# A change to a kernel

A Trainium2 kernel in raw Bass for eight cores. Each change is traced through the code before it is run; then its result is given, and at the end why.

## The inputs

From the reference program:

~~~python
D_MODEL = 2048
BATCH = 4
SEQ = 2048
DEPTH = 1
DEC_BATCH = 128
DEC_SEQ = 8
N_META = 16
SSD_HEADS = 32
SSD_HEAD_DIM = 64
SSD_D_INNER = SSD_HEADS * SSD_HEAD_DIM
SSD_GROUPS = 2
SSD_STATE = 128
SSD_CONV = 4
SSD_CONV_DIM = SSD_D_INNER + 2 * SSD_GROUPS * SSD_STATE
ML_HEADS = 8
ML_QK_DIM = 128
ML_V_DIM = 256
ML_D_INNER = ML_HEADS * ML_V_DIM
MIX_WIDTH = SSD_D_INNER + ML_D_INNER
D_FF = 5632
FFN_CONV = 3
CHUNK = 128
EPS = 1e-6
IN_SIZES = [SSD_D_INNER,
            SSD_CONV_DIM,
            SSD_HEADS,
            ML_HEADS * ML_QK_DIM,
            ML_HEADS * ML_QK_DIM,
            ML_D_INNER,
            ML_HEADS,
            ML_HEADS,
            ML_D_INNER]
IN_COLS = int(sum(IN_SIZES))
IN_SPLITS = [int(s) for s in np.cumsum(IN_SIZES)[:-1]]
def setup_inputs(seed: int = 0) -> dict:
    key = jax.random.key(seed)
    ks = jax.random.split(key, 32)
    f32 = jnp.float32
    nrm = lambda kk, shape, s: jax.random.normal(kk, shape, f32) * s
    dt0 = jnp.exp(jax.random.uniform(ks[16], (DEPTH, SSD_HEADS), f32, math.log(1e-3), math.log(1e-1)))
    return {
        "x_prompt": nrm(ks[0], (BATCH, SEQ, D_MODEL), 1.0),
        "x_sample": nrm(ks[1], (DEC_BATCH, DEC_SEQ, D_MODEL), 1.0),
        "state_ssd_conv": nrm(ks[2], (DEPTH, DEC_BATCH, SSD_CONV - 1, SSD_CONV_DIM), 1.0),
        "state_ssd": nrm(ks[3], (DEPTH, DEC_BATCH, SSD_HEADS, SSD_HEAD_DIM, SSD_STATE), 0.1),
        "state_mlstm_C": nrm(ks[4], (DEPTH, DEC_BATCH, ML_HEADS, ML_QK_DIM, ML_V_DIM), 0.1),
        "state_mlstm_n": jnp.abs(nrm(ks[5], (DEPTH, DEC_BATCH, ML_HEADS, ML_QK_DIM), 0.5)),
        "state_mlstm_m": nrm(ks[6], (DEPTH, DEC_BATCH, ML_HEADS), 0.5),
        "state_ffn_conv": nrm(ks[7], (DEPTH, DEC_BATCH, FFN_CONV - 1, 2 * D_FF), 1.0),
        "meta_tokens": nrm(ks[8], (N_META, D_MODEL), 1.0),
        "norm1_w": 1.0 + nrm(ks[9], (DEPTH, D_MODEL), 0.02),
        "w_in": nrm(ks[10], (DEPTH, D_MODEL, IN_COLS), D_MODEL ** -0.5),
        "ssd_conv_w": nrm(ks[11], (DEPTH, SSD_CONV, SSD_CONV_DIM), SSD_CONV ** -0.5),
        "ssd_conv_b": nrm(ks[12], (DEPTH, SSD_CONV_DIM), 0.02),
        "ssd_dt_bias": dt0 + jnp.log(-jnp.expm1(-dt0)),
        "ssd_A_log": jnp.log(jax.random.uniform(ks[13], (DEPTH, SSD_HEADS), f32, 1.0, 16.0)),
        "ssd_D": 1.0 + nrm(ks[14], (DEPTH, SSD_HEADS), 0.02),
        "ssd_norm_w": 1.0 + nrm(ks[15], (DEPTH, SSD_D_INNER), 0.02),
        "ml_i_bias": nrm(ks[17], (DEPTH, ML_HEADS), 0.1) - 1.0,
        "ml_f_bias": jax.random.uniform(ks[18], (DEPTH, ML_HEADS), f32, 3.0, 6.0),
        "ml_norm_w": 1.0 + nrm(ks[19], (DEPTH, ML_D_INNER), 0.02),
        "w_out": nrm(ks[20], (DEPTH, MIX_WIDTH, D_MODEL), MIX_WIDTH ** -0.5),
        "norm2_w": 1.0 + nrm(ks[21], (DEPTH, D_MODEL), 0.02),
        "w_up": nrm(ks[22], (DEPTH, D_MODEL, 2 * D_FF), D_MODEL ** -0.5),
        "ffn_conv_w": nrm(ks[23], (DEPTH, FFN_CONV, 2 * D_FF), FFN_CONV ** -0.5),
        "ffn_conv_b": nrm(ks[24], (DEPTH, 2 * D_FF), 0.02),
        "w_down": nrm(ks[25], (DEPTH, D_FF, D_MODEL), D_FF ** -0.5),
        "final_norm_w": 1.0 + nrm(ks[26], (D_MODEL,), 0.02),
    }
~~~

## The kernel

This version passes the check below. Parts that the changes do not touch are left out, as marked.

~~~python
import contextlib
import numpy as np
import concourse.bass as bass
import concourse.mybir as mybir
from concourse.bass_utils import run_bass_kernel_spmd
F32 = mybir.dt.float32
BF16 = mybir.dt.bfloat16
AF = mybir.ActivationFunctionType
ALU = mybir.AluOpType
AX = mybir.AxisListType
D = 2048
KC = 16
# ... lines 13 to 15 left out
EPS = 1e-6
# ... lines 17 to 19 left out
CF, LF = 9, 114
# ... lines 21 to 26 left out
LT = [LF] * 9 + [128]
# ... lines 28 to 64 left out
for n_, (name_, _) in enumerate(UNITS):
# ... lines 66 to 69 left out
    def __init__(self, at, by=1):
        self.at = at
# ... lines 72 to 103 left out
    st = []
# ... lines 105 to 119 left out
ORDER = [9] + list(range(9))
PREVC = {c: p for p, c in zip(ORDER, ORDER[1:])}
# ... lines 122 to 125 left out
QKV_STEPS = merge([("qk", n, h) for n in range(QK_SEGS) for h in range(2)] + halves("v", 40), QKV_SIDE)
O_STEPS = merge(halves("o", 40),
                [("ml", 9), ("cl", 0), ("cl", 1), ("kt", 9), ("kq", 9, 0), ("kq", 9, 1), ("sn0",), ("mp", 0, 0), ("mp", 0, 1)] +
# ... lines 129 to 138 stand in the diff
def build_nc(at):
    nc = bass.Bass("TRN2", target_bir_lowering=False)
    def din(name, shape, dt=F32):
# ... lines 142 to 161 left out
    with es:
        es.enter_context(nc.allow_non_contiguous_dma(reason="small strided state layouts"))
        def sb(name, shape, dt=F32):
            return es.enter_context(nc.sbuf_tensor(name, list(shape), dt))
        PS = es.enter_context(nc.psum_tensor("ps", [128, 4096], F32))
        def bank(i, n=1):
            return PS[:, i * 512:(i + n) * 512]
        def bankb(i):
            return PS[:, i * 512:(i + 1) * 512].bitcast(BF16)
# ... lines 171 to 177 stand in the diff
        rden = sb("rden", [128, 4, 8]); rsm = sb("rsm", [128, 2])
        AB = 197120
        arena = sb("arena", [128, AB // 2], BF16)
        def vb(off, n):
            assert off % 4 == 0 and off + 2 * n <= AB, (off, n)
            return arena[:, off // 2:off // 2 + n]
# ... lines 184 to 188 left out
        sel2, selT = cf[:, CF_SEL:CF_SEL + 16], cf[0:16, CF_SELT:CF_SELT + 128]
        identb, neg0, neg2 = cb[:, CB_ID:CB_ID + 128], cb[:, CB_N0:CB_N0 + 128], cb[:, CB_N2:CB_N2 + 128]
        onesb, sel2b, sel3 = cb[:, CB_ONE:CB_ONE + 1], cb[:, CB_SEL2:CB_SEL2 + 16], cb[:, CB_SEL3:CB_SEL3 + 32]
# ... lines 192 to 202 left out
        GT0 = R3 + 46160
# ... lines 204 to 208 left out
        sk = vf(GT0 + 7040, 80).rearrange("p (c h) -> p c h", c=10)
        thr = vf(GT0 + 7360, 80).rearrange("p (c h) -> p c h", c=10)
        decm = vf(GT0 + 7680, 72).rearrange("p (c h) -> p c h", c=9)
# ... lines 212 to 214 left out
        Sst, Sb, Cst = vf(SB0, 2048), vb(SB0 + 8192, 2048), vf(SB0 + 12288, 2048)
        WK = SB0 + 20480
# ... lines 217 to 249 left out
        o_ = [WK]
        def f4(n):
            v = vf(o_[0], n)
            o_[0] += 4 * n
            return v
        def f2(n):
            v = vb(o_[0], n)
            o_[0] += 2 * n
            return v
# ... lines 259 to 269 left out
        o_[0] = zst_base
# ... lines 271 to 274 left out
        etmp = [f4(512) for _ in range(2)]
        dtmp = vf(et_off, 1024)
        MT = [f2(512) for _ in range(2)]
        zs = f4(2048)
        snw = f4(2048)
        ybf = xtail
        assert o_[0] <= END, (o_[0], END)
# ... lines 282 to 293 stand in the diff
        CSb2 = vf(o_[0], 2048)
        v_c = [f2(2048), v_c1]
        yml = f2(2048)
        ml_base = o_[0]
        mnw = f4(2048)
        ob = [f4(512) for _ in range(5)]
        qm = [vb(R3 + 36928 + 4608 + 2048 * i, 1024).rearrange("p (h t) -> p h t", h=8) for i in range(2)]
        CSb = [f4(2048), f4(2048), CSb2]
        ks = [vb(SB0 + 4096, 1024), vb(SB0 + 10240, 1024)]
        assert o_[0] <= END, (o_[0], END)
# ... lines 304 to 310 stand in the diff
        hm = [vf(R3 + 36928 + 4616 * j, T) for j in range(16)]
        sq2, acc2 = vf(R3 + 36928 + 4616 * 16, T), vf(R3 + 36928 + 4616 * 17, T)
        xn2 = ygM
        gT = vb(R3, 44 * TY).rearrange("p (k t) -> p k t", k=44)
# ... lines 315 to 326 left out
        s_pe = sem("pe_done"); s_act = sem("act_done"); s_dve = sem("dve_done"); s_pool = sem("pool_done")
# ... lines 328 to 344 left out
        n_SSi, n_SSo, n_CSi, n_CSo = ([[Count(at, 16) for _ in range(2)] for _ in range(3)] for _ in range(4))
        n_zst, n_ob = ([Count(at, 16) for _ in range(n)] for n in (4, 5))
        n_qk, n_og = ([Count(at, 16) for _ in range(2)] for _ in range(2))
        n_hm, n_hmo, n_h2 = ([Count(at, 16) for _ in range(4)] for _ in range(3))
        def h64(ap):
            return ap.rearrange("p (h q) -> p h q", q=64)
        def chunk(c):
# ... lines 352 to 357 stand in the diff
            return LX[i - 9], xnT[:, :, OX[i - 9]:OX[i - 9] + LX[i - 9]]
        def xin_v(i):
            L = nm_src(i)[0]
# ... lines 361 to 365 left out
        def pe_prog(e):
# ... lines 367 to 582 left out
            for st in QKV_STEPS:
# ... lines 584 to 615 left out
                elif st[0] == "bt":
                    c = st[1]
                    L, off, _, _ = chunk(c)
                    if c != 9:
# ... lines 620 to 623 left out
                        e.wait_ge(s_act, at["exp", PREVC[c], 7])
# ... lines 625 to 627 left out
                elif st[0] == "yi":
                    c, hf = st[1:]
                    L, off, _, _ = chunk(c)
                    if hf == 0:
                        e.wait_ge(s_dve, at["yadd", PREVC[c], 1])
# ... lines 633 to 639 left out
                elif st[0] == "b":
                    c, hq = st[1:]
                    L, off, neg, _ = chunk(c)
# ... lines 643 to 696 left out
            def kq(c, hf, b):
                L, _, _, _ = chunk(c)
# ... lines 699 to 701 left out
                m.then_inc(s_pe, pe("kq", c, hf))
            def kt(c):
# ... lines 704 to 706 left out
                m.then_inc(s_pe, pe("kt", c))
            for st in O_STEPS:
# ... lines 709 to 716 left out
                elif st[0] == "kt":
                    e.wait_ge(s_qk[1], at["qk_in", 9])
                    kt(9)
                elif st[0] == "kq":
                    kq(9, st[2], 2 + st[2])
# ... lines 722 to 734 stand in the diff
                    if i == 0:
                        e.wait_ge(s_dve, at["qmks", q])
                    if i % 2 == 0:
                        e.wait_ge(s_act, at["Cscs", q, hf])
                        for h in range(4 * hf, 4 * hf + 4):
                            e.matmul(bank(2 + h // 2)[:, (h % 2) * 256:(h % 2) * 256 + 256], lhsT=qm[q % 2][:, h, :], rhs=Csc[hf][:, (h % 4) * 256:(h % 4) * 256 + 256],
                                     start=False, stop=q == 15 and h % 2 == 1)
                            m = e.matmul(bank(6)[:, h:h + 1], lhsT=qm[q % 2][:, h, :], rhs=nscs[:, q, h:h + 1], start=False, stop=q == 15 and h == 7)
                        m.then_inc(s_pe, pe("nums", q, hf))
# ... lines 744 to 753 left out
            for st in P1_STEPS:
# ... lines 755 to 767 left out
                        m.then_inc(s_pe, pe("p1", n))
                        if sg == 2:
                            at["w_used", ("p", j)] = pe.n
# ... lines 771 to 792 stand in the diff
                    L = LT[c]
                    e.wait_ge(s_dve, at["WT", c, hf])
                    e.wait_ge(s_act, at["Csc", c, hf])
# ... lines 796 to 813 stand in the diff
                    L = LT[c]
                    if i:
                        e.wait_ge(s_dve, at["C_add", c, i - 1])
                    elif c:
# ... lines 818 to 824 stand in the diff
            e.wait_ge(s_dve, at["C_add", 8, 3])
            e.wait_ge(s_dve, at["yml", 8, 1])
            for j in range(16):
                if j >= 2:
                    e.wait_ge(s_dve, at["hm", j - 2])
                chan_block("p", 16 + j, 0, ygM, SEG_T, 3 * (j % 2), ("p2", j))
# ... lines 831 to 836 left out
            for j in range(44):
                for gv in range(2):
                    b0 = 3 * ((gv + 1) % 2)
# ... lines 840 to 848 left out
            for j in range(16):
                b0 = 3 * (j % 2)
                if j >= 2:
                    e.wait_ge(s_dve, at["h2", j - 2])
                for kc in range(44):
# ... lines 854 to 859 left out
                    if i % 16 == 15:
                        m.then_inc(s_pe, pe("w_used", ("dn", i // 16)))
# ... lines 862 to 868 left out
        def act_prog(e):
            def own():
                e.wait_ge(s_act, act.n)
            def nm_sq(i):
# ... lines 873 to 878 left out
                e.activation(out=sq_v(i), in_=xin_v(i), func=AF.Square).then_inc(s_act, act("nm_sq", i))
            def nm_rt(i):
# ... lines 881 to 885 left out
                e.activation(out=rbt[i % 2][:, 0:L], in_=bank(b)[:, 0:L], func=AF.Sqrt, bias=EPS).then_inc(s_act, act("nm_rt", i))
            def soft(tag, g, L, n):
# ... lines 888 to 890 left out
                e.activation(out=g["T1"][0:L, 0:n], in_=g["T1"][0:L, 0:n], func=AF.Ln, bias=1.0).then_inc(s_act, act("l1", tag))
# ... lines 892 to 903 left out
            for blk in range(19):
                if blk < 18:
# ... lines 906 to 909 left out
                    e.activation(out=cbufP[i][:, 3:3 + PT], in_=bank(3 * i, 3)[:, 0:PT], func=AF.Copy).then_inc(s_act, act("pconv_in", blk))
                    own()
                    e.activation(out=caccP[i][:, 0:PT], in_=cbufP[i][:, 3:3 + PT], func=AF.Identity, bias=cbi[:, blk:blk + 1], scale=cw[:, blk, 3:4]).then_inc(s_act, act("ptap", blk))
# ... lines 913 to 916 left out
            for st in PK_STEPS:
                if st[0] == "pxt":
# ... lines 919 to 922 left out
                    e.activation(out=x_tokp[0:LP, hf * 1024:hf * 1024 + 1024], in_=bankb(6)[0:LP, :], func=AF.Copy).then_inc(s_act, act("px_tok", c, hf))
                elif st[0] == "pbt":
# ... lines 925 to 928 left out
                    e.activation(out=B_tokp[0:LP, :], in_=bankb(6)[0:LP, 0:256], func=AF.Copy).then_inc(s_act, act("pB_tok", c))
            e.wait_ge(s_pe, at["psu", 8])
            e.wait_ge(s_dve, at["kst", 17])
            e.activation(out=Sst, in_=bank(2, 4), func=AF.Copy).then_inc(s_act, act())
            own()
            e.activation(out=Sb, in_=Sst, func=AF.Copy).then_inc(s_act, act("S_pre"))
            at["Sb", 0, 0] = at["Sb", 0, 1] = act.n
            def C_pre(cbk):
                e.wait_ge(s_pe, at["pC", 9 * cbk + 8])
                e.activation(out=Cst[:, cbk * 512:cbk * 512 + 512], in_=bank(6 + cbk % 2), func=AF.Copy).then_inc(s_act, act("C_pre", cbk))
            for st in PV_STEPS:
# ... lines 940 to 943 left out
                else:
# ... lines 945 to 948 left out
                    e.activation(out=vst[n % 3][0:LP, :], in_=bank(n % 2)[0:LP, :], func=AF.Copy).then_inc(s_act, act("vst", n))
# ... lines 950 to 955 left out
            for tag, g, L, cs, NC in (("f", gF, LF, slice(0, 9), 9), ("s", gS, 128, slice(9, 10), 1)):
# ... lines 957 to 960 left out
                e.activation(out=ecum[0:L, cs, :], in_=Wv[0:L, :, 0:32], func=AF.Exp).then_inc(s_act, act())
# ... lines 962 to 977 left out
            for blk in range(21):
                if blk < 20:
# ... lines 980 to 990 left out
                    e.activation(out=cacc[i][:, 0:CW1 - 3], in_=cb_[:, 3:CW1], func=AF.Identity, bias=cbi[:, blk:blk + 1], scale=cw[:, blk, 3:4]).then_inc(s_act, act("tap", blk))
# ... lines 992 to 998 left out
            def x_tok_ev(c, hf, b):
                L = LT[c]
                e.wait_ge(s_pe, at["xt", c, hf])
                if c != 9 and hf == 0:
                    e.wait_ge(s_pe, at["py", PREVC[c], 7])
                    e.wait_ge(s_dve, at["dadd", PREVC[c]])
                    e.wait_ge(s_dve, at["xtail", PREVC[c]])
                e.activation(out=x_tok[0:L, hf * 1024:hf * 1024 + 1024], in_=bankb(b)[0:L, :], func=AF.Copy).then_inc(s_act, act("x_tok", c, hf))
            def B_tok_ev(c, b):
# ... lines 1008 to 1013 left out
                e.activation(out=B_tok[0:L, :], in_=bankb(b)[0:L, 0:256], func=AF.Copy).then_inc(s_act, act("B_tok", c))
            own()
            for st in Z_STEPS:
# ... lines 1017 to 1032 left out
                elif st[0] == "sp":
# ... lines 1034 to 1037 left out
                    e.activation(out=Sbs[hf], in_=SS[q % 3][:, hf * 1024:hf * 1024 + 1024], func=AF.Copy).then_inc(s_act, act("Sbs", q, hf))
# ... lines 1039 to 1043 left out
            for st in QKV_STEPS:
                if st[0] in ("qk", "v"):
# ... lines 1046 to 1052 left out
                    if st[0] == "qk":
                        w_ = QKSEG[n % 3][1]
                        e.activation(out=qst[m % 3][:, 0:w_], in_=bank(n % 3)[:, 0:w_], func=AF.Copy).then_inc(s_act, act("qk_ev", n))
                    else:
                        L = LT[n % 10]
                        e.activation(out=qst[m % 3][0:L, :], in_=bank(n % 3)[0:L, :], func=AF.Copy).then_inc(s_act, act("v_ev", n))
                elif st[0] == "xt":
                    x_tok_ev(st[1], st[2], 7)
                elif st[0] == "bt":
                    c = st[1]
                    L = LT[c]
                    if c != 9:
                        B_tok_ev(c, 7)
                        e.wait_ge(s_dve, at["mt", PREVC[c], 7])
                    e.wait_ge(s_pe, at["CB", c])
                    e.activation(out=CBs[0:L, :, 0:L], in_=bank(3)[0:L, 0:256].rearrange("p (g t) -> p g t", g=2)[:, :, 0:L], func=AF.Copy).then_inc(s_act, act("CB_sb", c))
# ... lines 1069 to 1077 left out
                elif st[0] == "su" and st[1] < 8:
# ... lines 1079 to 1081 left out
                    e.activation(out=Sb[:, hf * 1024:hf * 1024 + 1024], in_=Sst[:, hf * 1024:hf * 1024 + 1024], func=AF.Copy).then_inc(s_act, act("Sb", c + 1, hf))
                elif st[0] == "g":
# ... lines 1084 to 1087 left out
                    e.activation(out=zs[0:L, :], in_=y[0:L, :], func=AF.Square, accum_out=ssqS[0:L, c:c + 1]).then_inc(s_act, act())
                    own()
                    if c != 9:
                        e.wait_ge(s_dve, at["ybf", PREVC[c]])
                    e.activation(out=rsm[0:L, 0:1], in_=ssqS[0:L, c:c + 1], func=AF.Sqrt, bias=EPS, scale=1.0 / D).then_inc(s_act, act("ssqS", c))
                elif st[0] == "yt":
# ... lines 1094 to 1096 left out
                    e.activation(out=ygS[:, hf * 8:hf * 8 + 8, off:off + L], in_=bankb(7).rearrange("p (j t) -> p j t", j=8)[:, :, 0:L], func=AF.Copy).then_inc(s_act, act("ygT", c, hf))
# ... lines 1098 to 1102 left out
            for st in O_STEPS:
                if st[0] == "o":
# ... lines 1105 to 1111 left out
                    e.activation(out=ob[n % 5][0:L, :], in_=bank(n % 2)[0:L, :], func=AF.Tanh, scale=0.5).then_inc(s_act, act("o_ev", n))
                    if n >= 2:
                        og_store(n - 2)
                elif st[0] == "mp":
                    q, hf = st[1:]
                    e.wait_ge(s_CSi[q % 3][hf], at["CS_in", q, hf])
                    if q:
                        e.wait_ge(s_pe, at["nums", q - 1, hf])
                    else:
                        e.wait_ge(s_dve, at["nnew"])
                    for j in range(4):
                        h = 4 * hf + j
                        m = e.activation(out=Csc[hf][:, j * 256:j * 256 + 256], in_=CSb[q % 3][:, h * 256:h * 256 + 256], func=AF.Copy, scale=decms[:, h, q:q + 1])
                    m.then_inc(s_act, act("Cscs", q, hf))
            og_store(38)
# ... lines 1127 to 1140 stand in the diff
                for hf in range(2):
                    e.wait_ge(s_CSo[i][hf], at["CS_out", (15, 13, 14)[i], hf])
            for st in P1_STEPS:
                if st[0] == "sfin":
                    e.wait_ge(s_pe, at["nums", 15, 1])
# ... lines 1146 to 1157 stand in the diff
                    sq_heads(c, hf, 4)
                    rt_heads(c, hf)
                elif st[0] in ("yn", "sy"):
                    c, hf = (9, st[1]) if st[0] == "sy" else st[1:]
                    L, off = LT[c], OT[c]
                    e.wait_ge(s_pe, at["yn", c, hf])
                    e.activation(out=ygM[:, hf * 8:hf * 8 + 8, off:off + L], in_=bankb(7).rearrange("p (j t) -> p j t", j=8)[:, :, 0:L], func=AF.Copy).then_inc(s_act, act("ygM", c, hf))
            for j in range(16):
# ... lines 1166 to 1168 left out
                e.activation(out=sq2, in_=hm[j], func=AF.Square).then_inc(s_act, act("sq2", j))
            e.wait_ge(s_pe, at["n2"])
            e.activation(out=acc2, in_=bank(0, 3)[:, 0:T], func=AF.Sqrt, bias=EPS).then_inc(s_act, act("r2"))
# ... lines 1172 to 1174 left out
            for j in range(44):
                for gv in range(2):
# ... lines 1177 to 1184 left out
                    e.activation(out=cb_[:, 0:FT], in_=ps[:, 0:FT], func=AF.Copy).then_inc(s_act, act())
                    e.activation(out=cbs[:, :, 2:10], in_=pss, func=AF.Copy).then_inc(s_act, act())
                    e.wait_ge(s_fh[(j // 4) % 3], at["fh_in", j // 4])
                    e.activation(out=cbs[:, :, 0:2], in_=fhv, func=AF.Copy).then_inc(s_act, act())
                    e.activation(out=pff[:, jj, :], in_=ps[:, FT - 2:FT], func=AF.Copy).then_inc(s_act, act())
                    own()
                    e.activation(out=fhv, in_=pss[:, :, 6:8], func=AF.Copy).then_inc(s_act, act("up_in", j, gv))
                    e.activation(out=ac[:, 0:CW2 - 2], in_=cb_[:, 2:CW2], func=AF.Identity, bias=fbi[:, jj:jj + 1], scale=fw[:, jj, 2:3]).then_inc(s_act, act("ftap", j, gv))
                e.wait_ge(s_dve, at["fconv", j, 0])
                e.activation(out=caf[0][:, 0:CW2 - 2], in_=caf[0][:, 0:CW2 - 2], func=AF.Silu).then_inc(s_act, act("g_silu", j))
            for j in range(16):
                for si, (o, n) in enumerate(SEG_Y):
# ... lines 1197 to 1199 left out
                    e.activation(out=sqf, in_=h2[j][:, o:o + n], func=AF.Square).then_inc(s_act, act("sqf", j, si))
            for si, (o, n) in enumerate(SEG_Y):
                e.wait_ge(s_pe, at["nf", si])
                e.activation(out=accf[:, o:o + n], in_=bank(si)[:, 0:n], func=AF.Sqrt, bias=EPS).then_inc(s_act, act("rf", si))
        def dve_prog(e):
            def own():
                e.wait_ge(s_dve, dve.n)
            def tt(out, a, b, op, *ev):
                return e.tensor_tensor(out=out, in0=a, in1=b, op=op).then_inc(s_dve, dve(*ev))
            def stt(out, a, s, b, op0, op1, *ev):
                return e.scalar_tensor_tensor(out=out, in0=a, scalar=s, in1=b, op0=op0, op1=op1).then_inc(s_dve, dve(*ev))
            def copy(out, a, *ev):
                return e.tensor_copy(out=out, in_=a).then_inc(s_dve, dve(*ev))
            def recip(out, a, *ev):
                return e.reciprocal(out=out, in_=a).then_inc(s_dve, dve(*ev))
            def nm(i):
# ... lines 1216 to 1218 left out
                if i >= 9:
                    if i >= 11:
                        e.wait_ge(s_pe, at["nm_ps", i - 2])
                    e.tensor_reduce(out=sst[i % 2][:, 0:L], in_=sq_v(i).rearrange("p k t -> p t k"), axis=AX.X, op=ALU.add).then_inc(s_dve, dve("nm_red", i))
# ... lines 1223 to 1284 left out
            e.tensor_scalar(out=gP["SK"][0:LP, :], in0=gP["SK"][0:LP, :], scalar1=QKS, scalar2=None, op0=ALU.mult).then_inc(s_dve, dve("sk", "p"))
# ... lines 1286 to 1327 left out
            for tag, g, L, NC in (("f", gF, LF, 9), ("s", gS, 128, 1)):
                def v3(ap, w, L=L, NC=NC):
                    return ap[0:L, 0:w * NC].rearrange("p (c h) -> p c h", c=NC)
                cs = slice(0, 9) if tag == "f" else slice(9, 10)
# ... lines 1332 to 1394 left out
            for tag, g, L, cs, NC in (("f", gF, LF, slice(0, 9), 9), ("s", gS, 128, slice(9, 10), 1)):
# ... lines 1396 to 1399 left out
                e.wait_ge(s_act, at["sk", tag])
                e.tensor_scalar(out=sk[0:L, cs, :], in0=sk[0:L, cs, :], scalar1=QKS, scalar2=None, op0=ALU.mult).then_inc(s_dve, dve("gates_done"))
# ... lines 1402 to 1411 left out
            for st in Z_STEPS:
# ... lines 1413 to 1418 left out
                elif st[0] == "sp":
                    q, hf = st[1:]
                    r = q % 2
                    if hf == 0:
# ... lines 1423 to 1428 left out
                        e.tensor_scalar(out=Bm[r], in0=B_tok[:, :], scalar1=sel2[:, q:q + 1], scalar2=None, op0=ALU.mult).then_inc(s_dve, dve("CmBm", q))
# ... lines 1430 to 1456 left out
            for st in QKV_STEPS:
# ... lines 1458 to 1470 left out
                elif st[0] == "b":
                    c, hq = st[1:]
                    L = LT[c]
                    if hq == 1 and c != 9:
                        e.wait_ge(s_pe, at["yt", PREVC[c], 1])
# ... lines 1476 to 1497 left out
                elif st[0] == "g":
# ... lines 1499 to 1504 left out
                    recip(rsm[0:L, 1:2], rsm[0:L, 0:1])
# ... lines 1506 to 1508 left out
                    else:
                        e.wait_ge(s_pe, at["su", c, 1])
                    stt(ybf[0:L, :], y[0:L, :], rsm[0:L, 1:2], snw[0:L, :], ALU.mult, ALU.mult, "ybf", c)
# ... lines 1512 to 1525 stand in the diff
                    if hf == 0:
                        continue
                    cbk, c = n // 10, n % 10
                    L = LT[c]
# ... lines 1530 to 1539 left out
                elif st[0] == "sn0":
# ... lines 1541 to 1546 left out
                    copy(nscs[:, :, :], nnew[:, :, :])
                    own()
                    tt(nnew[:, :, :], nnew[:, :, :], nupd[:, :].rearrange("p (h s) -> p s h", h=8), ALU.add, "nnew")
                elif st[0] == "mp" and st[2] == 0:
                    q, r = st[1], st[1] % 2
                    if q >= 2:
# ... lines 1553 to 1559 stand in the diff
                        e.wait_ge(s_CSi[q % 3][i // 2], at["CS_in", q, i // 2])
                    e.wait_ge(s_act, at["Cscs", q, i // 2])
                    e.wait_ge(s_pe, at["cus", q, i])
                    for j in range(2):
# ... lines 1564 to 1584 stand in the diff
                    if c != 9:
                        e.wait_ge(s_pe, at["yn", PREVC[c], 1])
                for j in range(4):
                    h = 4 * hf + j
                    stt(yml[0:L, h * 256:(h + 1) * 256], bank(b0 + j // 2)[0:L, (j % 2) * 256:(j % 2) * 256 + 256], f_[:, j:j + 1], og[c % 2][0:L, h * 256:(h + 1) * 256],
                        ALU.mult, ALU.mult, "yml", c, hf)
            for st in P1_STEPS:
                if st[0] == "p1":
# ... lines 1593 to 1596 left out
                    o, w_ = QKSEG[sg]
                    e.wait_ge(s_pe, at["p1", n])
                    e.wait_ge(s_xr[j % 3], at["xr_in", j])
# ... lines 1600 to 1640 stand in the diff
                tt(hm[j], hm[j], bank(3 * (j % 2), 3)[:, 0:T], ALU.add, "hm", j)
                e.wait_ge(s_act, at["sq2", j])
                own()
                if j == 0:
                    copy(acc2, sq2, "acc2", j)
                else:
                    tt(acc2, acc2, sq2, ALU.add, "acc2", j)
# ... lines 1648 to 1668 left out
            for j in range(16):
                e.wait_ge(s_pe, at["dn", j])
# ... lines 1671 to 1687 left out
        def pool_prog(e):
# ... lines 1689 to 1691 left out
            e.memset(ssqM[:], 0.0).then_inc(s_pool, pool("zeroed"))
# ... lines 1693 to 1697 left out
        def sp_prog(e):
# ... lines 1699 to 1748 left out
            for st in QKV_STEPS:
# ... lines 1750 to 1762 left out
                elif st[0] == "b" and st[2] == 0 and st[1] != 9:
                    e.wait_ge(s_act, at["ssqS", PREVC[st[1]]])
# ... lines 1765 to 1774 left out
            def ml_load(c):
                r = c % 2
                L, o = LT[c], OT[c]
                e.dma_start(out=qc[r][:, :, 0:L], in_=qks[0, :, :, o:o + L]).then_inc(s_qk[r], n_qk[r]())
                e.dma_start(out=kc_[r][:, :, 0:L], in_=qks[1, :, :, o:o + L]).then_inc(s_qk[r], n_qk[r]())
                for r0, r1 in cut(L):
                    e.dma_start(out=v_c[r][r0:r1, :], in_=vsp[c, r0:r1, :]).then_inc(s_qk[r], n_qk[r]("qk_in", c))
# ... lines 1782 to 1809 left out
            def xr_load(j):
                if j >= 3:
                    e.wait_ge(s_h1[j % 3], at["h1_out", j - 3])
                e.dma_start(out=h1b[j % 3], in_=xres[j]).then_inc(s_xr[j % 3], n_xr[j % 3]("xr_in", j))
            for st in P1_STEPS:
# ... lines 1815 to 1818 left out
                elif st[0] == "ml":
                    c = st[1]
                    if c == 1:
                        e.wait_ge(s_dve, at["yml", 9, 1])
                        e.wait_ge(s_pe, at["cus", 15, 3])
                    elif c:
                        e.wait_ge(s_dve, at["yml", c - 2, 1])
                        e.wait_ge(s_pe, at["cu", c - 2, 3])
                    ml_load(c)
                    og_load(c)
                elif st[0] == "p1" and st[2] and st[1] % 3 == 2:
# ... lines 1830 to 1837 stand in the diff
            e.wait_ge(s_pe, at["yn", 8, 1])
            e.wait_ge(s_pst, at["p_C"])
            for i in range(3):
                e.wait_ge(s_h1[i], at["h1_out", 15 - (15 - i) % 3])
# ... lines 1842 to 1887 left out
        for _ in range(3):
# ... lines 1889 to 1903 left out
def weight_map(w):
# ... lines 1905 to 1920 left out
    dn = chan_units(w_dn)
# ... lines 1922 to 1959 left out
    for L in lens:
# ... lines 1961 to 1994 left out
        st = {k: w[k][0, sl] for k in ("state_ssd_conv", "state_ssd", "state_mlstm_C", "state_mlstm_n", "state_mlstm_m", "state_ffn_conv")}
# ... lines 1996 to 2020 left out
~~~

## The check

Each version is built for the chip and then run in the instruction-level simulator with its race detector on. The run must end, and the outputs must be finite and agree with the reference within bounds. A version can fail by a data race, a semaphore race, a deadlock, NaN or inf, wrong values, a read of memory that it has not written, or a refusal by the build. The simulator fills memory that was never written with NaN and refuses most reads of bytes that still belong to an earlier tile.

## Change 1, to the kernel above

~~~diff
--- before.py
+++ after.py
@@ -129,10 +129,12 @@
                 [s for q in range(16) for s in ([("ms", q, 0), ("ms", q, 1)] + ([("mp", q + 1, 0)] if q < 15 else []) + [("ms", q, 2), ("ms", q, 3)] +
                                                 ([("mp", q + 1, 1)] if q < 15 else []))])
 def ml_steps(c):
-    st = [("ml", c + 1)] if c < 8 else []
-    st += [("kt", c), ("kq", c, 0), ("cd", c), ("kq", c, 1), ("nu", c, 0), ("cu", c, 0), ("cu", c, 1), ("nu", c, 1), ("cu", c, 2), ("cu", c, 3)]
+    def nxt(*st):
+        return [st] if c < 8 else []
+    st = nxt("ml", c + 1) + [("nu", c, 0), ("cu", c, 0), ("cu", c, 1)] + nxt("kt", c + 1) + [("ho", c, 0)] + nxt("cs", c + 1, 0)
+    st += [("nu", c, 1)] + nxt("kq", c + 1, 0) + [("cu", c, 2), ("cu", c, 3)] + nxt("kq", c + 1, 1) + [("ho", c, 1)] + nxt("cs", c + 1, 1)
     return st + [("yn", c, 0), ("yn", c, 1)]
-P1_SIDE = [("sfin",), ("sy", 0), ("sy", 1)]
+P1_SIDE = [("sfin",), ("cs", 0, 0), ("cs", 0, 1), ("sy", 0), ("sy", 1), ("kt", 0), ("kq", 0, 0), ("kq", 0, 1)]
 for c_ in range(9):
     P1_SIDE += ml_steps(c_)
 P1_STEPS = [("og", 9), ("ml", 0)] + merge([("p1", n, h) for n in range(48) for h in range(2)], P1_SIDE)
@@ -171,7 +173,7 @@
         cf = sb("cfs", [128, CF_N]); cb = sb("cbs", [128, CB_N], BF16); pp = sb("pps", [128, PP_N])
         gw = sb("gw", [128, KC, 48], BF16)
         halo_s = sb("halo_s", [128, 20, 16, 3]); pcv = sb("pcv", [128, 20, 3]); pff = sb("pff", [128, 88, 2])
-        nst = sb("nst", [128, 8]); nsf = sb("nsf", [128, 8]); nsc = sb("nsc", [128, 8], BF16)
+        nst = sb("nst", [128, 8]); nsf = sb("nsf", [128, 8]); nsc = sb("nsc", [128, 2, 8], BF16)
         nall = sb("nall", [128, 16, 8]); nnew = sb("nnew", [128, 16, 8]); nscs = sb("nscs", [128, 16, 8], BF16)
         mall = sb("mall", [8, 16]); mnew = sb("mnew", [8, 16])
         mrow = sb("mrow", [128, 8])[:, :]; ssqS = sb("ssqS", [128, 16]); ssqM = sb("ssqM", [128, 10, 8])
@@ -282,12 +284,12 @@
         o_[0] = R3 + 36928
         Csc = [f2(1024) for _ in range(2)]
         nupd = f4(128)
-        assert o_[0] <= GT0
+        ksal1, WT1 = vb(o_[0], 1024), vb(o_[0] + 2048, 1024)
+        assert o_[0] + 4096 <= GT0
         o_[0] = SB0
         qc = [f2(1024).rearrange("p (h t) -> p h t", h=8) for _ in range(2)]
         kc_ = [f2(1024).rearrange("p (h t) -> p h t", h=8) for _ in range(2)]
-        ksal = f2(1024)
-        WT = f2(1024)
+        ksal, WT = ([f2(1024), v] for v in (ksal1, WT1))
         assert o_[0] <= SB0 + 12288
         o_[0] = WK
         v_c1 = f2(2048)
@@ -304,7 +306,7 @@
         o_[0] = ml_base
         og = [f4(2048) for _ in range(2)]
         h1b = [f4(1154) for _ in range(3)]
-        jk = f4(256)
+        jk = [f4(256) for _ in range(4)]
         assert o_[0] <= END, (o_[0], END)
         ygS = XT
         ygM = vb(0, 16 * T).rearrange("p (b t) -> p b t", b=16)
@@ -352,6 +354,8 @@
             return LT[c], OT[c], (neg2 if c == 9 else neg0), (U2 if c == 9 else U0)
         def cut(L):
             return [(0, 112), (112, L)] if L == LF else [(0, L)]
+        def par(c):
+            return 0 if c == 9 else c % 2
         def nm_src(i):
             if i < 9:
                 return LP, xnP[:, :, LP * i:LP * i + LP]
@@ -722,13 +726,13 @@
                 elif st[0] == "sn0":
                     e.wait_ge(s_dve, at["ksal", 9])
                     for h in range(8):
-                        m = e.matmul(bank(7)[:, h * 16:h * 16 + 16], lhsT=ksal[:, h * 128:(h + 1) * 128], rhs=sel2b, start=True, stop=True)
+                        m = e.matmul(bank(7)[:, h * 16:h * 16 + 16], lhsT=ksal[0][:, h * 128:(h + 1) * 128], rhs=sel2b, start=True, stop=True)
                     m.then_inc(s_pe, pe("nups"))
                     e.wait_ge(s_dve, at["WT", 9, 1])
                     for h in range(8):
-                        e.matmul(bank(2 + h // 2)[:, (h % 2) * 256:(h % 2) * 256 + 256], lhsT=WT[:, h * 128:(h + 1) * 128], rhs=v_c[1][:, h * 256:(h + 1) * 256],
+                        e.matmul(bank(2 + h // 2)[:, (h % 2) * 256:(h % 2) * 256 + 256], lhsT=WT[0][:, h * 128:(h + 1) * 128], rhs=v_c[1][:, h * 256:(h + 1) * 256],
                                  start=h % 2 == 0, stop=False)
-                        e.matmul(bank(6)[:, h:h + 1], lhsT=WT[:, h * 128:(h + 1) * 128], rhs=onesb, start=h == 0, stop=False)
+                        e.matmul(bank(6)[:, h:h + 1], lhsT=WT[0][:, h * 128:(h + 1) * 128], rhs=onesb, start=h == 0, stop=False)
                 elif st[0] == "ms":
                     q, i = st[1:]
                     hf = i // 2
@@ -771,22 +775,24 @@
                 elif st[0] in ("sy", "yn"):
                     c, hf = (9, st[1]) if st[0] == "sy" else st[1:]
                     L = LT[c]
-                    e.wait_ge(s_dve, at["yml", c, 1])
+                    e.wait_ge(s_dve, at["yml", c, hf])
                     if hf:
                         e.wait_ge(s_act, at["ygM", c, 0])
+                    elif c == 8:
+                        e.wait_ge(s_act, at["ygM", 7, 1])
                     elif c != 9:
-                        e.wait_ge(s_dve, at["ksal", c])
+                        e.wait_ge(s_dve, at["ksal", c + 1])
                     for j in range(8):
                         m = e.transpose(bankb(7)[:, j * 128:j * 128 + L], yml[0:L, (hf * 8 + j) * 128:(hf * 8 + j) * 128 + 128], identb[0:L, 0:L])
                     m.then_inc(s_pe, pe("yn", c, hf))
                 elif st[0] == "kt":
                     c = st[1]
                     e.wait_ge(s_qk[c % 2], at["qk_in", c])
-                    e.wait_ge(s_act, at["ygM", PREVC[c], 1])
+                    e.wait_ge(s_act, at["ygM", c - 1 if c else 9, 1] if c < 2 else at["ygM", c - 2, 1])
                     kt(c)
                 elif st[0] == "kq":
                     c, hf = st[1:]
-                    e.wait_ge(s_dve, at["WT", c, 0] if hf else at["yml", PREVC[c], 1])
+                    e.wait_ge(s_dve, at["WT", c, 0] if hf else at["WT", c - 1, 1] if c else at["yml", 9, 1])
                     kq(c, hf, 3)
                 elif st[0] == "nu":
                     c, hf = st[1:]
@@ -796,18 +802,18 @@
                     e.wait_ge(s_dve, at["nsc", c])
                     if hf:
                         e.wait_ge(s_dve, at["yml", c, 0])
-                        e.wait_ge(s_act, at["ssqM", c, 0])
                     else:
+                        e.wait_ge(s_dve, at["yml", PREVC[c], 1])
                         e.wait_ge(s_dve, at["ksal", c])
                         for h in range(8):
-                            e.matmul(bank(6)[:, 8 + h:9 + h], lhsT=ksal[0:L, h * 128:(h + 1) * 128], rhs=onesb[0:L, :], start=True, stop=True)
+                            e.matmul(bank(6)[:, 8 + h:9 + h], lhsT=ksal[par(c)][0:L, h * 128:(h + 1) * 128], rhs=onesb[0:L, :], start=True, stop=True)
                     for j in range(4):
                         h = 4 * hf + j
                         np_ = bank(4 + j // 2)[0:L, (j % 2) * 256:(j % 2) * 256 + 256]
-                        e.matmul(np_, lhsT=WT[0:L, h * L:h * L + L], rhs=v_c[c % 2][0:L, h * 256:(h + 1) * 256], start=j % 2 == 0, stop=False)
+                        e.matmul(np_, lhsT=WT[par(c)][0:L, h * L:h * L + L], rhs=v_c[c % 2][0:L, h * 256:(h + 1) * 256], start=j % 2 == 0, stop=False)
                         e.matmul(np_, lhsT=qc[c % 2][:, h, 0:L], rhs=Csc[hf][:, j * 256:j * 256 + 256], start=False, stop=j % 2 == 1)
-                        e.matmul(bank(6)[0:L, h:h + 1], lhsT=WT[0:L, h * L:h * L + L], rhs=onesb[0:L, :], start=True, stop=False)
-                        m = e.matmul(bank(6)[0:L, h:h + 1], lhsT=qc[c % 2][:, h, 0:L], rhs=nsc[:, h:h + 1], start=False, stop=True)
+                        e.matmul(bank(6)[0:L, h:h + 1], lhsT=WT[par(c)][0:L, h * L:h * L + L], rhs=onesb[0:L, :], start=True, stop=False)
+                        m = e.matmul(bank(6)[0:L, h:h + 1], lhsT=qc[c % 2][:, h, 0:L], rhs=nsc[:, c % 2, h:h + 1], start=False, stop=True)
                     m.then_inc(s_pe, pe("nu", c, hf))
                 elif st[0] == "cu":
                     c, i = st[1:]
@@ -818,7 +824,7 @@
                         e.wait_ge(s_dve, at["C_add", c - 1, 3])
                     for j in range(2):
                         h = 2 * i + j
-                        m = e.matmul(bank(2)[:, j * 256:j * 256 + 256], lhsT=ksal[0:L, h * 128:(h + 1) * 128], rhs=v_c[c % 2][0:L, h * 256:(h + 1) * 256], start=True, stop=True)
+                        m = e.matmul(bank(2)[:, j * 256:j * 256 + 256], lhsT=ksal[par(c)][0:L, h * 128:(h + 1) * 128], rhs=v_c[c % 2][0:L, h * 256:(h + 1) * 256], start=True, stop=True)
                     m.then_inc(s_pe, pe("cu", c, i))
             e.wait_ge(s_dve, at["h1", 47])
             e.wait_ge(s_act, at["ygM", 8, 1])
@@ -1127,14 +1133,17 @@
             og_store(39)
             def sq_heads(c, hf, b0):
                 L = LT[c]
+                own()
                 for j in range(4):
-                    own()
-                    m = e.activation(out=jk[0:L, :], in_=bank(b0 + j // 2)[0:L, (j % 2) * 256:(j % 2) * 256 + 256], func=AF.Square, accum_out=ssqM[0:L, c, 4 * hf + j:4 * hf + j + 1])
-                    m.then_inc(s_act, act("ssqM", c, hf))
+                    m = e.activation(out=jk[j][0:L, :], in_=bank(b0 + j // 2)[0:L, (j % 2) * 256:(j % 2) * 256 + 256], func=AF.Square, accum_out=ssqM[0:L, c, 4 * hf + j:4 * hf + j + 1])
+                m.then_inc(s_act, act("ssqM", c, hf))
             def rt_heads(c, hf):
                 L = LT[c]
                 e.wait_ge(s_dve, at["rin", c, hf])
-                e.activation(out=rden[0:L, 2, 4 * hf:4 * hf + 4], in_=rden[0:L, 2, 4 * hf:4 * hf + 4], func=AF.Sqrt, scale=1.0 / 256).then_inc(s_act, act("rt", c, hf))
+                own()
+                for j in range(4 * hf, 4 * hf + 4):
+                    m = e.activation(out=rden[0:L, 0, j:j + 1], in_=ssqM[0:L, c, j:j + 1], func=AF.Sqrt, scale=1.0 / 256, bias=rden[0:L, 2, j:j + 1])
+                m.then_inc(s_act, act("rt", c, hf))
             for i in range(5):
                 e.wait_ge(s_ob[i], at["og_st", 35 + i])
             for i in range(3):
@@ -1146,12 +1155,15 @@
                     for hf in range(2):
                         sq_heads(9, hf, 2 + 2 * hf)
                         rt_heads(9, hf)
-                elif st[0] == "cd":
-                    c = st[1]
-                    for hf in range(2):
-                        e.wait_ge(s_dve, at["cdec", c])
-                        e.wait_ge(s_pe, at["nu", c - 1, hf] if c else at["nums", 15, hf])
-                        e.activation(out=Csc[hf], in_=Cst[:, hf * 1024:hf * 1024 + 1024], func=AF.Copy).then_inc(s_act, act("Csc", c, hf))
+                elif st[0] == "cs":
+                    c, hf = st[1:]
+                    e.wait_ge(s_pe, at["nu", c - 1, hf] if c else at["nums", 15, hf])
+                    if c:
+                        e.wait_ge(s_dve, at["C_add", c - 1, 2 * hf + 1])
+                    for j in range(4):
+                        h = 4 * hf + j
+                        m = e.activation(out=Csc[hf][:, j * 256:j * 256 + 256], in_=Cst[:, h * 256:h * 256 + 256], func=AF.Copy, scale=decm[:, c, h:h + 1])
+                    m.then_inc(s_act, act("Csc", c, hf))
                 elif st[0] == "nu":
                     c, hf = st[1:]
                     e.wait_ge(s_pe, at["nu", c, hf])
@@ -1512,14 +1524,14 @@
             def ksal_of(c):
                 L = LT[c]
                 e.wait_ge(s_pe, at["kt", c])
-                tt(ksal[0:L, :].rearrange("p (h d) -> p h d", h=8), bankb(7)[0:L, :].rearrange("p (h d) -> p h d", h=8), sk[0:L, c, :].unsqueeze(2).to_broadcast([L, 8, 128]),
+                tt(ksal[par(c)][0:L, :].rearrange("p (h d) -> p h d", h=8), bankb(7)[0:L, :].rearrange("p (h d) -> p h d", h=8), sk[0:L, c, :].unsqueeze(2).to_broadcast([L, 8, 128]),
                    ALU.mult, "ksal", c)
             def WT_of(c, hf, b):
                 L, _, _, U = chunk(c)
                 e.wait_ge(s_pe, at["kq", c, hf])
                 for j in range(4):
                     h = 4 * hf + j
-                    stt(WT[0:L, h * L:h * L + L], bank(b)[0:L, j * L:j * L + L], sk[0:L, c, h:h + 1], U[0:L, 0:L], ALU.mult, ALU.mult, "WT", c, hf)
+                    stt(WT[par(c)][0:L, h * L:h * L + L], bank(b)[0:L, j * L:j * L + L], sk[0:L, c, h:h + 1], U[0:L, 0:L], ALU.mult, ALU.mult, "WT", c, hf)
             for st in O_STEPS:
                 if st[0] == "o":
                     n, hf = st[1:]
@@ -1553,7 +1565,7 @@
                         e.wait_ge(s_pe, at["cus", q - 2, 3])
                         e.memset(qm[r][:, :, 8 * (q - 2):8 * (q - 2) + 8], 0.0).then_inc(s_dve, dve())
                     copy(qm[r][:, :, 8 * q:8 * q + 8], qc[1][:, :, 8 * q:8 * q + 8])
-                    e.tensor_scalar(out=ks[r], in0=ksal[:, :], scalar1=sel2[:, q:q + 1], scalar2=None, op0=ALU.mult).then_inc(s_dve, dve("qmks", q))
+                    e.tensor_scalar(out=ks[r], in0=ksal[0][:, :], scalar1=sel2[:, q:q + 1], scalar2=None, op0=ALU.mult).then_inc(s_dve, dve("qmks", q))
                 elif st[0] == "ms":
                     q, i = st[1:]
                     if i % 2 == 0:
@@ -1564,21 +1576,19 @@
                         h = 2 * i + j
                         v = CSb[q % 3][:, h * 256:h * 256 + 256]
                         stt(v, v, decms[:, h, q:q + 1], bank(7)[:, j * 256:j * 256 + 256], ALU.mult, ALU.add, "cadd", q, i)
-            def head_out(c, hf, b0):
+            def head_den(c, hf):
                 L = LT[c]
-                dn, ad, t_, f_ = (rden[0:L, i, 4 * hf:4 * hf + 4] for i in range(4))
-                copy(dn, bank(6)[0:L, 4 * hf:4 * hf + 4])
-                own()
+                dn, ad, t_ = bank(6)[0:L, 4 * hf:4 * hf + 4], rden[0:L, 1, 4 * hf:4 * hf + 4], rden[0:L, 2, 4 * hf:4 * hf + 4]
                 stt(ad, dn, -1.0, dn, ALU.mult, ALU.max)
                 own()
                 tt(ad, ad, thr[0:L, c, 4 * hf:4 * hf + 4], ALU.max)
                 own()
-                stt(t_, ad, 256.0 * EPS, ad, ALU.mult, ALU.mult)
-                own()
-                e.wait_ge(s_act, at["ssqM", c, hf])
-                tt(t_, t_, ssqM[0:L, c, 4 * hf:4 * hf + 4], ALU.add, "rin", c, hf)
+                stt(t_, ad, EPS, ad, ALU.mult, ALU.mult, "rin", c, hf)
+            def head_out(c, hf, b0):
+                L = LT[c]
+                f_ = rden[0:L, 3, 4 * hf:4 * hf + 4]
                 e.wait_ge(s_act, at["rt", c, hf])
-                recip(f_, t_)
+                recip(f_, rden[0:L, 0, 4 * hf:4 * hf + 4])
                 own()
                 if hf == 0:
                     e.wait_ge(s_og[c % 2], at["og_in", c])
@@ -1600,41 +1610,46 @@
                     v = h1b[j % 3][:, o:o + w_]
                     tt(v, v, bank(n % 2)[:, 0:w_], ALU.add, "h1", n)
                 elif st[0] == "sfin":
+                    for hf in range(2):
+                        e.wait_ge(s_pe, at["nums", 15, hf])
+                        head_den(9, hf)
                     head_out(9, 0, 2)
                     head_out(9, 1, 4)
                 elif st[0] == "kt":
                     c = st[1]
-                    if c:
-                        e.wait_ge(s_pe, at["cu", c - 1, 3])
+                    if c >= 2:
+                        e.wait_ge(s_pe, at["cu", c - 2, 3])
+                    elif c == 1:
+                        e.wait_ge(s_pe, at["nums", 15, 1])
                     ksal_of(c)
                 elif st[0] == "kq":
                     c, hf = st[1:]
-                    if hf == 0 and c:
-                        e.wait_ge(s_pe, at["nu", c - 1, 1])
+                    if hf == 0 and c >= 2:
+                        e.wait_ge(s_pe, at["nu", c - 2, 1])
                     WT_of(c, hf, 3)
-                elif st[0] == "cd":
+                elif st[0] == "cs" and st[2] == 0:
                     c = st[1]
                     own()
-                    v = Cst[:, :].rearrange("p (h v) -> p h v", h=8)
-                    tt(v, v, decm[:, c, :].unsqueeze(2).to_broadcast([128, 8, 256]), ALU.mult, "cdec", c)
+                    if c >= 2:
+                        e.wait_ge(s_pe, at["nu", c - 2, 1])
                     tt(nsf[:], nst[:], decm[:, c, :], ALU.mult)
-                    own()
-                    if c:
-                        e.wait_ge(s_pe, at["nu", c - 1, 1])
-                    copy(nsc[:], nsf[:], "nsc", c)
+                    tt(nsc[:, c % 2, :], nst[:], decm[:, c, :], ALU.mult, "nsc", c)
                 elif st[0] == "nu":
                     c, hf = st[1:]
                     e.wait_ge(s_pe, at["nu", c, hf])
                     if hf == 0:
                         tt(nst[:], nsf[:], bank(6)[:, 8:16], ALU.add, "n_new", c)
-                    head_out(c, hf, 4)
+                    head_den(c, hf)
+                elif st[0] == "ho":
+                    head_out(st[1], st[2], 4)
                 elif st[0] == "cu":
                     c, i = st[1:]
-                    v = Cst[:, i * 512:i * 512 + 512]
                     e.wait_ge(s_pe, at["cu", c, i])
                     e.wait_ge(s_act, at["Csc", c, i // 2])
-                    own()
-                    tt(v, v, bank(2), ALU.add, "C_add", c, i)
+                    for j in range(2):
+                        h = 2 * i + j
+                        v = Cst[:, h * 256:h * 256 + 256]
+                        stt(v, v, decm[:, c, h:h + 1], bank(2)[:, j * 256:j * 256 + 256], ALU.mult, ALU.add, "C_add", c, i)
             for j in range(16):
                 e.wait_ge(s_pe, at["p2", j])
                 e.wait_ge(s_hm[j % 4], at["hm_in", j])
@@ -1830,8 +1845,8 @@
                     j = st[1] // 3
                     e.wait_ge(s_dve, at["h1", 3 * j + 2])
                     e.dma_start(out=h1s[j], in_=h1b[j % 3]).then_inc(s_h1[j % 3], n_h1[j % 3]("h1_out", j))
-                    if j + 3 < 16:
-                        xr_load(j + 3)
+                    if 1 <= j < 14:
+                        xr_load(j + 2)
             e.wait_ge(s_dve, at["C_add", 8, 3])
             e.dma_start(out=p_C, in_=Cst).then_inc(s_pst, n_pst("p_C"))
             e.dma_start(out=p_n, in_=nst[:]).then_inc(s_out, n_out())
~~~

### Trace

1. Hunks in order.
 - `ml_steps`: reordered to ml(c+1), nu0, cu0, cu1, kt(c+1), ho0, cs(c+1,0), nu1, kq(c+1,0), cu2, cu3, kq(c+1,1), ho1, cs(c+1,1), yn0, yn1. `P1_SIDE` gains a prologue for c=0.
 - `nsc` becomes [128,2,8]. `ksal` and `WT` become pairs; the second halves sit after `nupd`. `jk` becomes four. `par(c)` is added.
 - PE waits for yn, kt, kq, nu change.
 - ACT: `sq_heads` has one `own()`; `rt_heads` runs four Sqrt with bias pointers; `cs` scales `Cst` by `decm`.
 - DVE: `head_den` is split from `head_out`; `C_add` becomes a fused stt; nsc and nsf change.
 - SP: `xr_load` is later by one tile.

2. Space. `Csc` is 2×2048 B, `nupd` 512, so `o_[0]` = R3+36928+4608 = R3+41536. `ksal1` and `WT1` take 4096 B, ending at R3+45632, and GT0 = R3+46160. It fits. But `qm` starts at R3+36928+4608 = R3+41536, with two of 2048 B: exactly the bytes of `ksal1` and `WT1`. So `ksal[1]`/`WT[1]` alias `qm[0]`/`qm[1]`. First writers are c=1. DVE kt 1 waits `at["nums", 15, 1]`, the last PE reader of `qm`, and DVE itself wrote `qm` earlier with `own`-like ordering through PE's `qmks` wait. WT 1 follows on DVE after that wait. The alias closes. `hm` covers R3+36928 onward too, loaded after `at["yn", 8, 1]`; the last readers of `ksal1`/`Csc` are c=7 and c=8, before yn 8 on PE. PE completes matmuls in order.

3. `jk`: +3072 B. `ml_base` = WK + v_c1 4096 + CSb2 8192 + v_c[0] 4096 + yml 4096 = WK+20480, provided nothing left out lies between. Then og 16384, h1b 13848, jk 4096 total 34328. The earlier layout at `ml_base` had mnw 8192, ob 10240 and CSb 16384, that is 34816 ending under END. So 34328 fits. Aliasing with `CSb[1]`: bytes from 8192+10240+8192=26624 to 34816. h1b spans 16384 to 30232 and jk 30232 to 34328, inside CSb[1], as the first jk was (30232 to 31256). ACT waits `CS_out` for every slot i and both halves before P1, which closes jk.

4. `par`: c=9→0, 0→0, 1→1, ..., 8→0. Does ksal[0] for c=0 overwrite c=9's data while read? DVE kt 0 adds no wait for c<1 to the one for PE's kt in `ksal_of`. Readers of `ksal[0]` from c=9: PE nups (early), DVE `ks` tensor_scalar for q up to 15. PE sn0 also reads WT[0]. DVE `ks` q=15 is earlier on DVE, and its completion: PE q=15 waited `qmks`. In DVE before kt 0 stands sfin, which waits `at["nums", 15, hf]`, PE after `qmks` 15. So closed. WT[0] at c=0: readers are c=9 matmuls in sn0, before nums. Closed. ks buffers: SB0+4096 and SB0+10240; `ksal[0]` is at SB0+8192..10240 and `WT[0]` at 10240..12288. So WT[0] aliases `ks[1]`, and kc_ begins at SB0+4096, aliasing `ks[0]`. `ks[1]` is read by PE cus 15. WT 0 is written after DVE waited what? In the O steps DVE waits `at["cus", 15, 3]` before cadd 15,3, so it is ordered. ml 1 loads qc[1],kc_[1] (SB0+6144); ml 0's kc_[0] aliases ks[0], unchanged here.

5. PE kt. Bank 7 used by kt, yn. PE order: prologue sfin, cs, cs, sy0, sy1, kt0, kq0,0, kq0,1, then c=0: nu, cu, cu, kt 1, nu1, kq(1,0), cu, cu, kq(1,1), yn 0,0, yn 0,1. kt 0 waits `ygM 9,1`: ACT read bank 7 after sy1. kt 1 waits `ygM 0 if c... `: expression `c - 1 if c else 9` for c=1 gives `at["ygM", 0, 1]`. kt 1 precedes yn (0,0) in PE order. Is that a deadlock? Precedence: `at["ygM", c - 1 if c else 9, 1] if c < 2 else at["ygM", c - 2, 1]`. For c=1 this is key ("ygM",0,1), whose ACT evacuation waits `at["yn", 0, 1]`, issued by PE later in the same stream.

6. Is c=1's order really so? `ml_steps(0)`: nxt("ml",1), nu 0 0, cu 0 0, cu 0 1, `nxt("kt", c + 1)` = kt 1, ho, cs, nu 0 1, kq, cu, cu, kq, ho, cs, then `("yn", 0, 0), ("yn", 0, 1)`. `merge` interleaves with p1 steps and, by its use with paired halves, keeps each list's order; its body is left out. So PE at kt 1 waits for `ygM 0 1`, ACT issues it on step yn 0 1 after `e.wait_ge(s_pe, at["yn", 0, 1])`, and PE issues that only after kt 1.ACT's counter can not pass that value otherwise: every `act(...)` increment comes from its own instruction in order. The three parties form a cycle.

7. Could an increment from elsewhere meet it? `s_act` is incremented by activations carrying `act(...)`; the value at `ygM 0 1` counts all of those up to the yn 0 1 activation inclusive. The ACT queue stalls at `yn 0 0`, waiting for `pe("yn", 0, 0)`, so its count stays below. PE cannot proceed because its sequencer waits in program order. Trip c=0 closes (`ygM 9 1`, sy1 precedes kt 0), c=2 closes (`ygM 0 1`, yn 0 1 lies in `ml_steps(0)` before kt 2 in `ml_steps(1)`), c=8 waits `ygM 6 1`, also earlier. Only c=1 is circular.

8. Remaining places. yn c waits `at["ksal", c + 1]`, which itself needs kt c+1, so kt before yn is the intended order and confirms the reading of the steps. kq c=0 waits `yml 9 1`; kq 1,0 waits `at["WT", 0, 1]`, earlier. nu 0,0 waits `yml 9 1`, produced by sfin: DVE `head_den` gives `rin`, ACT `sq_heads` then `rt_heads` waits `rin`; no cycle there. DVE `head_den` stt reads `dn` from PSUM as both tensor inputs.

9. That last point needs care: `stt(ad, dn, -1.0, dn, ALU.mult, ALU.max)` now has `dn = bank(6)[...]` in both in0 and in1. The Trainium skill's PSUM page says a VectorE instruction may take at most one tensor input from PSUM; given two, the second reads as zeros with no error on the chip. With zeros, max(-dn, 0) would replace |dn|, understating the denominator for positive dn. Whether the builder refuses this operand pair is not shown; if it builds and simulates it faithfully, sfin would compute a wrong `ad`. This is a second fault, possibly a refusal at build, which would come before any run.

10. `rt_heads`: bias pointer `rden[:,2,j]` is EPS·ad²; Sqrt(ssq/256 + EPS·ad²) matches the removed formula (t=256·EPS·ad²+ssq, scaled 1/256). Csc with `decm` scale, and C_add fused with `decm`, equal the old pre-scaled sum; ACT reads `Cst` before DVE writes, by the wait on `Csc`. `xr_load(j + 2)` waits `h1_out` of j-1, one store earlier: for j=1 loads tile 3, for j=13 tile 15; tiles 0 to 2 rest on left-out startup lines.

11. Weighing. The circular wait at kt 1 is certain on every schedule from the printed steps: PE holds at `ygM 0 1`, whose producer needs a PE instruction behind it. The double PSUM input is a second suspicion, as a build refusal or wrong values; it depends on unseen builder behaviour. The forecast is a deadlock in P1, at kt 1.

Verdict before the run: it deadlocks (chance of passing: 3 in 100).

### Result

The version was refused by the build.

~~~text
AssertionError: scalar_tensor_tensor: in0 and in1 cannot both be in PSUM; an instruction reads at most one non-scalar input from PSUM (copy one to SBUF first)
  line 1895, in build_nc: block.vector(dve_prog)
  line 1615, in dve_prog: head_den(9, hf)
  line 1582, in head_den: stt(ad, dn, -1.0, dn, ALU.mult, ALU.max)
  line 1222, in stt: return e.scalar_tensor_tensor(out=out, in0=a, scalar=s, in1=b, op0=op0, op1=op1).then_inc(s_dve, dve(*ev))
~~~

## Trying a fix

Step 9 found it: line 1582 in `head_den` passes `bank(6)` as both in0 and in1. The copy to SBUF that the change removed can return. Steps 5 to 7 hold too: `kt` 1 waits for `ygM` 0,1, which lies ahead; it needs `ygM` 9,1.

~~~diff
--- before.py
+++ after.py
@@ -789,5 +789,5 @@
                     c = st[1]
                     e.wait_ge(s_qk[c % 2], at["qk_in", c])
-                    e.wait_ge(s_act, at["ygM", c - 1 if c else 9, 1] if c < 2 else at["ygM", c - 2, 1])
+                    e.wait_ge(s_act, at["ygM", c - 2 if c >= 2 else 9, 1])
                     kt(c)
                 elif st[0] == "kq":
@@ -1579,5 +1579,7 @@
             def head_den(c, hf):
                 L = LT[c]
-                dn, ad, t_ = bank(6)[0:L, 4 * hf:4 * hf + 4], rden[0:L, 1, 4 * hf:4 * hf + 4], rden[0:L, 2, 4 * hf:4 * hf + 4]
+                dn, ad, t_ = (rden[0:L, i, 4 * hf:4 * hf + 4] for i in range(3))
+                copy(dn, bank(6)[0:L, 4 * hf:4 * hf + 4])
+                own()
                 stt(ad, dn, -1.0, dn, ALU.mult, ALU.max)
                 own()
~~~

The `stt` reads SBUF only. `rden` row 0 is free again: each half's `recip` follows `rt` and ends before the next copy, and `rin` orders ACT's overwrite after it. `kt` 1 now waits backward; `nu` 0,0 already waits for `ksal` 0, so bank 7 is free. All other printed waits point backward in the step list. The left-out waits and the aliasing of `ksal1` and `WT1` with `qm` are the remaining risk. Chance of passing: 84 in 100.

The patched version passed the check.

The run confirms that the two hunks together pass; it was not made on a chip, and neither hunk was tested alone. The patch cures both faults, giving up only the direct read of `bank(6)`. The wait for `ygM` 9,1 in `kt` 1 adds nothing, since `kt` 0 already waited for that on PE. The forecast's "All other printed waits point backward in the step list" is too broad: some wait for another engine's part of their own step, as `ksal_of` does for `kt`. Such a wait closes no cycle, because PE issues that `kt` without waiting for the `ksal` it feeds.

## Why change 1 failed

The rule that decides the case is the limit of one non-scalar PSUM input for a VectorE instruction. The Trainium skill's PSUM page states it, pointer scalars not counted, and the builder asserts it while the vector program is being recorded. Before the change, `copy(dn, bank(6)[0:L, 4 * hf:4 * hf + 4])` put the denominators into `rden`, so the same `stt` read SBUF twice.

The wait of `kt` breaks a second rule: an engine runs its program in order, so it must not wait for an event that needs one of its own later instructions. Before the change, `kt` for c stood at the head of `ml_steps(c)`, after both `yn` steps of the previous chunk, so its wait for their `ygM` looked back. In the new order `kt` 1 needs bank 7 free of `kt` 0, which `at["ksal", 0]` in `nu` 0,0 gives, and of `sy` 1, which `kt` 0's own wait gives.

On a chip. The build refuses this version, so no program exists and nothing reaches a chip.

The trace in hindsight. Step 9 reached the line and the rule, but left open whether the builder refuses the pair, and step 11 then ranked it below the deadlock as resting on "unseen builder behaviour". The check lists a refusal by the build among the ways to fail, and a refusal precedes any run. The removed `copy(dn, ...)` showed why the pair had been legal.

The circular wait of steps 5 to 7 stands in the printed code, but no run showed it: the first version was refused before it could run, and the patched version no longer has it.

Step 3 miscounts `ml_base`. `CSb2 = vf(o_[0], 2048)` does not advance `o_[0]`; `v_c[0]` and `yml` lie over those 8192 bytes, so `ml_base` is WK+12288, not WK+20480. The comparison of 34328 with 34816 is unaffected.

Step 7 misplaces the stall of ACT. ACT would stop earlier, at its step `("nu", 0, 1)`, where `e.wait_ge(s_pe, at["nu", c, hf])` needs a PE step that also stands behind `kt` for c = 1, so it never reaches `yn` for c = 0. The cycle has two parties, PE and ACT, not the three of step 6. The circular wait itself is unaffected, so "Steps 5 to 7 hold too" in the section on the fix is right about that wait but not about these details.

To carry over. When a change drops a copy out of PSUM and lets a VectorE instruction read the bank directly, count the tensor inputs in PSUM of every instruction that used the copy. A breach of a stated operand rule that the builder checks ranks ahead of any deadlock met at run time.
